# A change to a kernel

A Trainium2 kernel in Tile. Each change is traced through the code before it is run; then its result is given, and at the end why.

## The inputs

From the reference program:

~~~python
D_MODEL = 1024
BATCH = 1
SEQ = 256
DEPTH = 2
HEAD_DIM = 64
NSA_HEADS = 8
NSA_KV_HEADS = 2
NSA_GROUP = NSA_HEADS // NSA_KV_HEADS
MOBA_HEADS = 8
MIX_WIDTH = (NSA_HEADS + MOBA_HEADS) * HEAD_DIM
ROT_DIM = HEAD_DIM // 4
ROPE_THETA = 500000.0
CMP_LEN = 32
CMP_STRIDE = 16
CMP_HIDDEN = 256
SLC_BLOCK = 64
SLC_TOPN = 16
WINDOW = 512
MOBA_BLOCK = 256
MOBA_TOPK = 3
Q_BLOCK = 128
SLC_CHUNK = 128
MOBA_CHUNK = 32
D_FF = 2816
EPS = 1e-6
NEG = -1e30
FORCE_BONUS = 1e4
NSA_Q_COLS = NSA_HEADS * HEAD_DIM
NSA_KV_COLS = 3 * 2 * NSA_KV_HEADS * HEAD_DIM
NSA_GATE_COLS = NSA_HEADS * 3
MOBA_COLS = 3 * MOBA_HEADS * HEAD_DIM
IN_COLS = NSA_Q_COLS + NSA_KV_COLS + NSA_GATE_COLS + MOBA_COLS
RW_HEADS = 8
RW_HEAD_DIM = 64
RW_WIDTH = RW_HEADS * RW_HEAD_DIM
RW_DECAY_RANK = 64
RW_ICLR_RANK = 64
RW_GATE_RANK = 128
RW_COLS = 3 * RW_WIDTH + RW_DECAY_RANK + RW_ICLR_RANK + RW_GATE_RANK
RW_GN_EPS = 64e-5
RET_HEADS = 4
RET_QK_DIM = 64
RET_V_DIM = 128
RET_CHUNK = 128
def setup_inputs(seed=0):
    out = dict(first_inputs(seed))
    for name, value in second_inputs(seed + 1).items():
        if name != "x":
            out[name + "_2"] = value
    return out
def setup_inputs(seed=0):
    import zlib
    import numpy as np
    out = dict(_drawn_inputs(seed))
    spreads = {}
    factors = {'norm_ffn1': 3.579,
     'norm_mix': 4.318,
     'pos_ck': 8.0,
     'norm_ffn2': 4.128,
     'rw_w_up_2': 8.0,
     'rw_a0_2': 6.018,
     'rw_k_k_2': 4.867,
     'rw_k_a_2': 4.236,
     'rw_lnx_g_2': 5.402,
     'rw_lnx_b_2': 8.0,
     'sg_ln_g_2': 6.443,
     'sg_ln_b_2': 23.897,
     'ffn_conv_b_2': 4.942,
     'sg_b_2': 3.03}
    for name, (base, spread) in spreads.items():
        noise = np.random.default_rng([zlib.crc32(name.encode()), seed]).standard_normal(out[name].shape)
        drawn = base * np.exp(spread * noise) if base else spread * noise
        out[name] = __import__('jax').numpy.asarray(drawn.astype(out[name].dtype))
    for name, factor in factors.items():
        out[name] = (out[name] * factor).astype(out[name].dtype)
    return out
~~~

## The kernel

This version passes the check below. Parts that the changes do not touch are left out, as marked.

~~~python
import math
from contextlib import ExitStack
import numpy as np
import concourse.bass as bass
import concourse.tile as tile
from concourse import mybir
F32 = mybir.dt.float32
F32R = mybir.dt.float32r
BF16 = mybir.dt.bfloat16
U32 = mybir.dt.uint32
AF = mybir.ActivationFunctionType
ALU = mybir.AluOpType
AX = mybir.AxisListType
P = 128
D = 1024
S = 256
NT = 2
DFF = 2816
DEPTH = 2
KD = D // P
# ... lines 21 to 24 left out
EM05 = math.exp(-0.5)
NORMS = ["norm_ffn1", "norm_mix", "norm_ffn2", "norm1_g_2", "norm2_g_2"]
def constants():
# ... lines 28 to 43 left out
    c["rope1"] = rope(np.power(f(500000.0), -(np.arange(0, 16, 2, dtype=f) / f(16))))
    c["rope2"] = rope(f(1.0) / np.power(f(10000.0), np.linspace(0.0, 1.0, 32, dtype=f)))
    lg = np.log(1.0 - 2.0 ** (-5.0 - np.arange(4)))
    diff = i[None, :] - i[:, None]
    dec = np.where(diff[:, None] >= 0, np.exp(np.maximum(diff, 0)[:, None] * lg[None, :, None]), 0.0)
    c["rdec"] = (0.125 * dec).reshape(P, -1)
# ... lines 50 to 57 stand in the diff
    c["moff"] = strict * (i[:, None] // 32 < i[None] // 32)
    j = np.arange(64)
    c["pair"] = (i[:, None] // 64 == j[None] // 32) & (i[:, None] % 32 == j[None] % 32)
    off, cols, o = {}, [], 0
    for k, v in c.items():
        off[k] = (o, v.shape[1])
# ... lines 64 to 71 left out
def lay_out(inputs):
# ... lines 73 to 78 left out
    out["gains"] = np.concatenate(gs + [a["norm_final"].reshape(KD, P).T], 1)
    out["pos"] = np.concatenate(
        [a[n][l].reshape(16, P).T for l in range(DEPTH) for n in ("pos_ck", "pos_cv")], 1
    )
    conv = np.concatenate([a["ffn_conv_w_2"], a["ffn_conv_b_2"][:, None]], 1)
    out["conv"] = conv.reshape(DEPTH, 4, 44, P).transpose(0, 3, 2, 1).reshape(DEPTH, P, 176)
# ... lines 85 to 92 stand in the diff
        out[n] = a[n]
    return {k: np.ascontiguousarray(v) for k, v in out.items()}
class Meter:
# ... lines 96 to 98 left out
        self.data, self.used, self.slot, self.cut, self.rings, self.last, self.func = {}, {}, {}, {}, {}, 0.0, None
# ... lines 100 to 108 left out
    def of(self, aps):
        return max((self.data.get(self.key(a), 0.0) for a in aps), default=0.0)
# ... lines 111 to 168 left out
            setattr(self, k, Metered(getattr(nc, k), n, meter))
class Task:
    def __init__(self, gen, rank):
# ... lines 172 to 181 stand in the diff
PARTS, SKEW = 2, 2
class Builder:
    def __init__(self, tc, ctx, A, out):
        self.tc, self.A, self.out = tc, A, out
        self.meter = Meter()
        nc = self.nc = Engines(tc.nc, self.meter)
        self.cp = ctx.enter_context(tc.tile_pool(name="cp", bufs=1))
        self.wp = ctx.enter_context(tc.tile_pool(name="wp", bufs=NRAW))
        self.up = ctx.enter_context(tc.tile_pool(name="up", bufs=5))
# ... lines 191 to 194 left out
        self.plan, self.dma_next, self.high_next, self.split_next, self.take_next = [], 0, 0, 0, 0
# ... lines 196 to 198 left out
    def constants(self):
        nc, A = self.nc, self.A
        self.x = [self.cp.tile([P, D], F32, name=f"x{t}") for t in range(NT)]
        for x in self.x:
            self.meter.cut[x.tensor.name] = 512
# ... lines 204 to 216 stand in the diff
            nc.scalar.dma_start(self.cst, A["cst"][:, P:])
        self.begin(rest(), 0)
    def load_x(self, b):
        c = slice(b * 512, (b + 1) * 512)
        for t in range(NT):
            self.nc.sync.dma_start(self.x[t][:, c], self.A["x"][t * P:(t + 1) * P, c])
    def begin(self, gen, rank=0):
        self.tasks.append(Task(gen, rank))
        self.tasks.sort(key=lambda x: x.rank)
# ... lines 226 to 246 left out
    def tick(self, limit=3.0):
        m = self.meter
        end = m.t["PE"] + limit
        between = any(x.rank < 0 for x in self.tasks)
        if not between:
            self.fetch(self.lagged)
        while m.t["PE"] < end:
            late = m.t["DVE"] > m.t["PE"] + 5.0
            task = next((x for x in self.runnable() if x.ready <= m.t["PE"] and not (late and x.rank > 2)), None)
            if task is None:
                break
            self.step(task)
        if between:
            self.fetch(self.lagged, PACE)
        self.lagged = self.freed
    def need(self, cond):
        while not cond():
            r = self.runnable()
            now = self.meter.t["PE"]
            self.step(next((x for x in r if x.ready <= now), None) or min(r, key=lambda x: x.ready))
    def join(self):
        self.need(lambda: not self.tasks)
    def c(self, name):
        o, n = COFF[name]
        return self.cst[:, o - P:o - P + n]
# ... lines 272 to 277 stand in the diff
        self.meter.new(t, tag, bufs)
        return t
    def small(self, name, n, bufs=4):
        return self.sp.tile([P, n], F32, tag=f"{name}", bufs=bufs, name=name)
    def bcast(self, ap, n):
        return bass.AP(tensor=ap.tensor, offset=ap.offset, ap=[[0, P], [1, n]])
    def row(self, l, name, n=512, o=0):
        t = self.u(f"row_{name}")
        self.nc.sync.dma_start(t[:, :n], self.bcast(self.A["rows"][l, ROWS[name] + o:ROWS[name] + o + n], n))
        return t
# ... lines 288 to 304 left out
                h = self.wp.tile([P, 1024], F32R, tag="wh", bufs=NSPLIT, name="wh")
# ... lines 306 to 317 left out
                lo = self.wp.tile([P, 1024], F32R, tag="wl", bufs=NSPLIT, name="wl")
# ... lines 319 to 326 left out
    def take(self, k, n):
        i = self.take_next
        assert self.plan[i][1:] == (k, n)
        while i not in self.parts:
            self.fetch(max(self.lagged, i + 1 - NSPLIT), now=True)
        self.take_next += 1
        return self.parts.pop(i)
    def free(self):
        self.freed += 1
# ... lines 336 to 340 left out
        for k0 in range(0, kn, per):
# ... lines 342 to 346 left out
    def rows_of(self, w, r0, k, c0, n):
        return w[r0:r0 + k * P, c0:c0 + n].rearrange("(k p) f -> p k f", p=P)
    def mm3(self, out, ah, al, bh, bl, first, last, shared=False):
        mm = self.nc.tensor.matmul
        mm(out, ah, bh, start=first, stop=False, skip_group_check=shared)
        mm(out, ah, bl, start=False, stop=False, skip_group_check=shared)
        mm(out, al, bh, start=False, stop=last, skip_group_check=shared)
    def proj(self, xT, kn, n, evac, tag="ps", head=False):
        ps = [self.ps(f"pj{t}", tag) for t in range(NT)]
        per = max(1, 1024 // n)
        first = min(NSPLIT - 1, kn // per) if head else 1
        if head:
            self.need(lambda: self.ready_xT[0])
        k0 = 0
        while k0 < kn:
            W = []
            for t in range(NT):
                k = k0
                for i in range(first):
                    kk = min(per, kn - k)
                    if t == 0:
                        W.append(self.take(kk, n))
                    wh, wl = W[i]
                    for j in range(kk):
                        ah, al = xT(k, t)
                        self.mm3(ps[t][:, :n], ah, al, wh[:, j], wl[:, j], k == 0, k == kn - 1)
                        k += 1
                        if t == NT - 1 and j == kk - 1:
                            self.free()
                        if k == kn:
                            evac(t, ps[t])
                        self.tick()
            k0, first = k, 1
    def accum(self, hT, kn, after, scale=1.0, tail=NSPLIT - 1):
        acc = [None, None]
        W = {}
        def mm(k, t, bs=(0, 1)):
            ah, al = hT(k, t)
            if acc[t] is None:
                acc[t] = [self.ps(f"acc{t}{b}", ("ps", "pq")[t]) for b in range(2)]
            wh, wl = W[k]
            for b in bs:
                c = slice(b * 512, (b + 1) * 512)
                self.mm3(acc[t][b], ah, al, wh[:, 0, c], wl[:, 0, c], k == 0, k == kn - 1)
                if t == NT - 1 and b == 1:
                    self.free()
                self.tick()
# ... lines 394 to 408 left out
    def rstd_of(self, ss, n, eps, cols=1):
# ... lines 410 to 420 left out
    def mean_sq(self, t):
# ... lines 422 to 428 left out
        self.nc.gpsimd.tensor_tensor(r, v, self.mh[:, 0:1], ALU.pow)
        return r
    def new_xT(self):
        self.xh = self.cp.tile([P, KD, NT, P], F32R, tag="xh", name="xh")
        self.xl = self.cp.tile([P, KD, NT, P], F32R, tag="xl", name="xl")
        for x in (self.xh, self.xl):
            self.meter.cut[x.tensor.name] = P
        self.rstd = [None, None]
        self.ready_xT = [0, 0]
        self.factor = []
    def norm(self, t, gi, wide=False, outer=None):
        nc = self.nc
        F = "p (k f) -> p k f"
        for i in range(2):
            yield from self.have(t, i)
            pt = self.ps("pt")
            for k in range(4):
                c = slice(k * P, (k + 1) * P)
                nc.tensor.transpose(pt[:, c], self.half(t, i)[:, c], self.ident)
# ... lines 448 to 463 left out
        self.rstd[t] = r
        if wide:
            yield
            if not self.factor:
                self.factor.append(self.u("factor"))
            pt = self.ps("pt")
            nc.tensor.matmul(pt[:, :P], r.to_broadcast([P, P]), self.ident, start=True, stop=True)
            nc.scalar.copy(self.factor[0][:, t * P:(t + 1) * P], pt[:, :P])
    def xT(self, k, t):
        self.need(lambda: self.ready_xT[t] > k // 4)
        return self.xh[:, k, t], self.xl[:, k, t]
    def turned(self, name, src, m=512):
        pt = self.ps("pt")
        for k in range(m // P):
            self.nc.tensor.transpose(pt[:, k * P:(k + 1) * P], src[:, k * P:(k + 1) * P], self.ident)
# ... lines 479 to 484 left out
    def gated_plan(self, wa, a0, wb, b0, wd):
        for f0 in range(0, DFF, 2 * P):
            for k0 in (0, 4):
                for w, c0 in ((wa, a0), (wb, b0)):
                    self.plan.append((self.rows_of(w, k0 * P, 4, c0 + f0, 2 * P), 4, 2 * P))
        self.accum_plan(wd, 0, DFF // P)
    def gated(self, act, after, scale):
        hT, rstd, factor = {}, self.rstd, self.factor
        tags = ("ps", "pq", "px", "px", "ps", "pq", "px", "px", "ps", "px", "px")
        for i in range(DFF // P // 2):
            ps = [self.ps("cf", tags[i]) for half in range(2)]
            for k0 in (0, 4):
                for half in range(2):
                    self.need(lambda: min(self.ready_xT) > k0 // 4)
                    wh, wl = self.take(4, 2 * P)
                    xs = [[x[:, k0 + k].rearrange("p t f -> p (t f)") for x in (self.xh, self.xl)] for k in range(4)]
                    def mm(f, k, w, x, first=False, last=False):
                        self.nc.tensor.matmul(ps[half][:, f * S:(f + 1) * S], w[:, k, f * P:(f + 1) * P], x, start=first,
                                              stop=last, skip_group_check=True)
                    for f in range(2):
                        for k in range(4):
                            mm(f, k, wh, xs[k][0], k0 + k == 0 and f == 0)
                            mm(f, k, wh, xs[k][1])
                            if k % 2:
                                self.tick()
                    for f in range(2):
                        for k in range(4):
                            mm(f, k, wl, xs[k][0], last=k0 + k == KD - 1)
                            if f == 1 and k == 3:
                                self.free()
                            if k == 3:
                                self.tick()
            self.begin(self.activated(act, i, ps, hT, rstd, factor))
        def get(k, t):
            self.need(lambda: k // 2 in hT)
            o = k % 2 * S + t * P
            return [h[:, o:o + P] for h in hT[k // 2]]
        self.accum(get, DFF // P, after, scale)
    def activated(self, act, i, ps, hT, rstd, factor):
        nc = self.nc
        yield lambda: None not in rstd and factor
        yield factor
        R = factor[0][:, None, :S].to_broadcast([P, 2, S])
        u = []
        for half in range(2):
            u.append(self.u("up"))
            nc.vector.tensor_tensor(u[half].rearrange("p (f s) -> p f s", f=2), ps[half].rearrange("p (f s) -> p f s", f=2),
                                    R, ALU.mult)
        yield from act(i, u)
        yield
        nc.vector.tensor_tensor(u[0], u[0], u[1], ALU.mult)
        h, lo = self.u("h", F32R), self.u("hl", F32R)
        nc.scalar.copy(h, u[0])
        yield
        nc.vector.tensor_tensor(lo, u[0], h.bitcast(F32), ALU.subtract)
        hT[i] = h, lo
    def ffn(self, after):
# ... lines 542 to 569 left out
    def residual(self, t, b, acc, scale=1.0):
# ... lines 571 to 588 left out
    def transpose4(self, name, src):
        pt = self.ps("pt")
        for k in range(4):
            self.nc.tensor.transpose(pt[:, k * P:(k + 1) * P], src[:, k * P:(k + 1) * P], self.ident)
        o = self.u(name)
        self.nc.scalar.copy(o, pt)
        return o.rearrange("p (k f) -> p k f", f=P)
# ... lines 596 to 652 left out
                    pt = self.ps("pt")
# ... lines 654 to 660 left out
        for c0, n in ((512, 512), (1024, 280), (0, 512), (1816, 512), (1304, 512), (2328, 512)):
# ... lines 662 to 664 left out
        nc, A = self.nc, self.A
# ... lines 666 to 668 left out
            def evac(t, ps):
                r.append(self.u(name))
                nc.scalar.activation(r[t][:, :m or n], ps[:, :m or n], AF.Copy, scale=self.rstd[t])
                if then is not None:
                    then(t, ps, r[t])
# ... lines 674 to 697 left out
        kc, vc, qT, kh, kl, qst = [], [], [], [], [], {}
# ... lines 699 to 703 left out
                pt = self.ps("pt")
# ... lines 705 to 734 left out
            pt = self.ps("pt")
# ... lines 736 to 754 left out
                pt = self.ps("pt")
# ... lines 756 to 772 left out
                    out[t] = self.ps("pv", "pq")
# ... lines 774 to 820 left out
                    out[t] = self.ps("pv", "px")
# ... lines 822 to 841 left out
        def get(k, t):
            self.need(lambda: (k // 4, t) in oT)
            h, lo = oT[k // 4, t]
            return h[:, k % 4], lo[:, k % 4]
# ... lines 846 to 851 left out
                c = self.up.tile([P, 4, 256], F32, tag="kr", name="wc")
# ... lines 853 to 877 left out
        pt = self.ps("pt")
        for a in range(2):
            nc.tensor.matmul(pt[:, a * 64:(a + 1) * 64], hs[:, a * P:(a + 1) * P], self.c("pair"), start=True, stop=True)
        pv = pt[:, :P].rearrange("p (a i g n) -> p a i g n", a=2, i=2, g=2)
# ... lines 882 to 932 left out
            pt = self.ps("pt")
# ... lines 934 to 960 left out
    def scaled(self, name, ps, t, n=512, func=AF.Copy):
        self.need(lambda: self.rstd[t] is not None)
        o = self.u(name)
        self.nc.scalar.activation(o[:, :n], ps[:, :n], func, scale=self.rstd[t])
        return o
    def mixer2_plan(self, l):
        w_in, w_b = self.A["w_in_2"][l], self.A["w_branch_2"][l]
        def cols(c0, n=512):
            self.proj_plan(w_in, 0, KD, c0, n)
# ... lines 970 to 1004 stand in the diff
        def turn(b, t, y):
# ... lines 1006 to 1019 stand in the diff
            self.proj(self.xT, KD, 512, lambda t, ps: r.append(self.scaled(name, ps, t, 512, func)))
            return r
        qk, rv, rg = group("qk"), group("rv"), group("rg", AF.Silu)
        self.begin(self.retention(qk, rv, rg, lambda t, y: turn(1, t, y)), 4)
# ... lines 1024 to 1028 left out
        def branch(b, hf):
            def get(kk, t):
                self.need(lambda: (b, t) in yT)
                h, lo = yT[b, t]
                return h[:, kk], lo[:, kk]
            def evac(t, ps):
                g = gates[b, hf][t]
                nc.vector.tensor_tensor(g, ps, g, ALU.mult)
                if (hf, t) in G:
                    nc.gpsimd.tensor_tensor(G[hf, t], G[hf, t], g, ALU.add)
                else:
                    G[hf, t] = g
# ... lines 1041 to 1053 left out
        def get(kk, t):
            self.need(lambda: (kk // 4, t) in GT)
            h, lo = GT[kk // 4, t]
            return h[:, kk % 4], lo[:, kk % 4]
# ... lines 1058 to 1072 left out
        pr = self.ps("pr")
# ... lines 1074 to 1099 left out
                p = self.ps("py")
# ... lines 1101 to 1122 left out
        nc, A = self.nc, self.A
# ... lines 1124 to 1152 left out
    def heads(self, ap):
        return ap.rearrange("p (h d) -> p h d", d=64)
    def wide(self, ap, n=8):
        return ap[:, :, None].to_broadcast([P, n, 64])
    def rw_init(self, l, st):
        nc, A = self.nc, self.A
        wa = self.u("waup")
        nc.sync.dma_start(wa[0:64], A["rw_w_up_2"][l])
        nc.sync.dma_start(wa[64:128], A["rw_a_up_2"][l])
        gu = self.u("gup")
        nc.sync.dma_start(gu, A["rw_g_up_2"][l])
        st["wa"], st["gu"] = wa, gu
        st["m"] = [self.up.tile([P, 8, P], F32, tag="kr", name="mrb") for t in range(NT)]
        lm = [self.u("lm") for i in range(2)]
# ... lines 1167 to 1273 stand in the diff
        Ld = self.u("Ld").rearrange("p (y f) -> p y f", f=32)
        off = {}
        def rest(t, par, pv):
            off[t, par] = self.u("Lo").rearrange(F, f=P)
            tt(off[t, par], pv, self.c("moff")[:, None].to_broadcast([P, 4, P]), ALU.mult)
        late = None
        for t in range(NT):
            for par in range(2):
# ... lines 1282 to 1289 stand in the diff
                    c = slice(32 * blk, 32 * blk + 32)
                    nc.scalar.copy(Ld[c, s0:s0 + 4], pv[c, :, c])
                if late:
                    rest(*late)
                late = t, par, pv
# ... lines 1295 to 1298 left out
        Lc = self.up.tile([P, 32, 32], F32, tag="kr", name="Lc")
        src = sysd.rearrange("b y s t -> (b y) s t")
        for hf in range(2):
            nc.sync.dma_start(Lc[hf * 64:hf * 64 + 64], src)
# ... lines 1303 to 1363 stand in the diff
                yield
                c = slice(h * 64, (h + 1) * 64)
                self.narrow(pX[:, c], lm[:, 0:P], v[t][:, c])
                self.narrow(pY[:, c], lm[:, P:2 * P], v[t][:, c])
            X.append(self.u("X"))
# ... lines 1369 to 1372 left out
        st.update(mrb=mrb, X=X, Y=Y)
    def rw_chain(self, l, st, done):
        nc = self.nc
        mm = nc.tensor.matmul
        tt = nc.vector.tensor_tensor
        yield lambda: "Lc" in st
        yield [st["Lc"].rearrange("p s t -> p (s t)"), st["T"].rearrange("p c t -> p (c t)")]
        kr, off, T, Lc = (st[n] for n in ("kr", "off", "T", "Lc"))
# ... lines 1381 to 1389 left out
        nc.sync.dma_start(invd.rearrange("h b y c t -> (h b y) c t"), T)
        yield [invd]
        for blk in range(4):
            for hf in range(2):
# ... lines 1394 to 1401 stand in the diff
            per = 8 // PARTS
            for s in range(7 + SKEW * (PARTS - 1)):
# ... lines 1404 to 1417 left out
                for g, kind, r in now:
# ... lines 1419 to 1421 left out
                    else:
                        nc.scalar.copy(sa[r, c], ps[r, c])
                yield
            return sa
        S0 = None
        for t in range(NT):
# ... lines 1428 to 1434 stand in the diff
            if t == 0:
# ... lines 1436 to 1443 stand in the diff
                pv = pN.rearrange("p (j f) -> p j f", f=P)
                for b in (0, 64):
                    c = slice(b, b + 64)
                    tt(S0[c, :, c], pv[c, :, c], st["fs"][c, :, None].to_broadcast([64, 4, 64]), ALU.mult)
                yield
            pY = self.ps("pY")
            for j in range(4):
                for h in (2 * j, 2 * j + 1):
                    c = slice(h * 64, (h + 1) * 64)
                    self.narrow(pY[:, c], mrb[t][:, h], sa[:, c])
            tt(Y[t], pY, Y[t], ALU.add)
# ... lines 1455 to 1461 stand in the diff
    def group_norm(self, lnx, y, v, bonus, g, done):
        nc = self.nc
        tt = nc.vector.tensor_tensor
        heads, wide = self.heads, self.wide
        m = self.small("gm", 8)
# ... lines 1467 to 1470 left out
        sq, bv = self.u("gsq"), self.u("gbv")
# ... lines 1472 to 1494 left out
def emit(tc, A, out, upto=None):
    with ExitStack() as ctx:
# ... lines 1497 to 1499 left out
        phases = phase_list()
        if upto is not None:
            phases = phases[upto[0]:upto[1]]
        for kind, l, gi, w in phases:
# ... lines 1504 to 1511 left out
        rows = {}
        def gain(i):
            if i < len(phases) and phases[i][0] == "norm":
                rows[i] = b.gain_row(phases[i][3])
                if i + 1 < len(phases):
# ... lines 1517 to 1523 stand in the diff
                i += 1
            if i == len(phases):
                for h in range(2):
                    yield from b.have(t, h)
# ... lines 1528 to 1534 stand in the diff
            b.begin(before(i, t), -1 - i)
        gain(0)
# ... lines 1537 to 1541 left out
        for i, (kind, l, gi, w) in enumerate(phases):
# ... lines 1543 to 1562 left out
    A = {
        k: nc.dram_tensor(k, v.shape, mybir.dt.from_np(v.dtype), kind="ExternalInput").ap() for k, v in arrays.items()
    }
# ... lines 1566 to 1570 left out
~~~

## The check

Each version is built for the chip and then run in the instruction-level simulator with its race detector on. The run must end, and the outputs must be finite and agree with the reference within bounds. A version can fail by a data race, a semaphore race, a deadlock, NaN or inf, wrong values, a read of memory that it has not written, or a refusal by the build. The simulator fills memory that was never written with NaN and refuses most reads of bytes that still belong to an earlier tile. Tile gives a tile its slot at its first write; tiles of one tag take their slots in the order in which the code first writes them, while other ready work may be reordered; a deadlock over slots is found when the kernel is built. The race detector takes semaphore waits and drains, with what follows from them, as order. Queue order serves between TensorE's matmuls and transposes, except in the row-tile case below; on another engine it does not order a compute instruction's write after an earlier compute instruction's read, whatever the distance. It also counts as data races, when nothing orders them, two engines on one PSUM bank and 32-partition quadrant, reads included; two matmuls from different row tiles of one tiling mode into one bank and quadrant; and two Pool instructions in which different Q7 cores both read or both write the same 16 partitions, the cores being counted from each operand's start partition. A wait on an engine's compute instruction covers its earlier compute instructions. Most reads of SBUF or PSUM bytes last written under another tensor's name are refused, padding included.

## Change 1, to the kernel above

~~~diff
--- before.py
+++ after.py
@@ -50,8 +50,8 @@
     c["rkdec"] = 0.125 * np.exp((127.0 - i)[:, None] * lg[None])
     qd = np.exp((i + 1.0)[None] * lg[:, None])
     c["rqdec"] = np.stack([np.repeat(qd[2 * a : 2 * a + 2], 64, axis=0) for a in range(2)], 1).reshape(P, -1)
-    c["tri"] = -EM05 * ((i[:, None] <= i[None]).astype(f) - (i[:, None] <= 63))
-    c["fcol"] = -EM05 * np.stack([i >= 64, i <= 63], 1)
+    c["tri"] = -EM05 * ((i[:, None] < np.arange(P + 1)[None]).astype(f) - (i[:, None] <= 63))
+    c["hind"] = i[:, None] // 64 == np.arange(2)[None]
     incl = (i[:, None] <= i[None]).astype(f)
     strict = (i[:, None] < i[None]).astype(f)
     c["mk3"] = np.concatenate([incl, strict, incl], 1)
@@ -85,8 +85,9 @@
     out["ws"] = a["sg_w_s_2"].transpose(0, 3, 1, 2).reshape(DEPTH, P, 512)
     out["sb"] = a["sg_b_2"].transpose(0, 2, 1)
     out["rows"] = np.concatenate(
-        [a[n].reshape(DEPTH, -1) for n in ("rw_mu_2", "rw_w0_2", "rw_a0_2", "rw_k_k_2", "rw_k_a_2", "rw_r_k_2",
-                                           "rw_lnx_g_2", "rw_lnx_b_2", "sg_ln_g_2", "sg_ln_b_2")], 1)
+        [a[n].reshape(DEPTH, -1) for n in ("rw_w0_2", "rw_lnx_g_2", "rw_lnx_b_2", "sg_ln_g_2", "sg_ln_b_2")], 1)
+    out["rwc"] = np.concatenate(
+        [a[n].reshape(DEPTH, -1, P).transpose(0, 2, 1) for n in ("rw_mu_2", "rw_a0_2", "rw_k_k_2", "rw_k_a_2", "rw_r_k_2")], 2)
     for n in ("w_ffn1_gate", "w_ffn1_up", "w_ffn1_down", "w_in", "w_ck1", "w_ck2", "w_cv1", "w_cv2", "w_out",
               "w_ffn2_gate", "w_ffn2_up", "w_ffn2_down", "norm_final", "w_in_2", "rw_w_up_2", "rw_a_up_2",
               "rw_g_up_2", "w_branch_2", "w_out_2", "ffn_w_up_2", "ffn_w_down_2", "final_g_2"):
@@ -172,10 +173,11 @@
         self.gen, self.rank = gen, rank
         self.ready = 0.0
         self.cond = None
-ROWS = {"mu": 0, "w0": 1792, "a0": 2304, "k_k": 2816, "k_a": 3328, "r_k": 3840, "lnx_g": 4352, "lnx_b": 4864,
-        "ln_g": 5376, "ln_b": 5888}
+ROWS = {"w0": 0, "lnx_g": 512, "lnx_b": 1024, "ln_g": 1536, "ln_b": 2048}
+RWC = {"mu": (0, 14), "a0": (14, 4), "k_k": (18, 4), "k_a": (22, 4), "r_k": (26, 4)}
 RET, SG, GATE = 1792, 3328, 4352
-NUNIT = 38
+RW_GROUPS = (("wag", 1536, 256), ("k", 512, 512), ("r", 0, 512), ("v", 1024, 512))
+NUNIT = 37
 NRAW, NSPLIT, AHEAD, PACE = 5, 6, 4, 2.0
 LEAD = 1
 FIRST = 2
@@ -204,13 +206,13 @@
         self.ident = self.cp.tile([P, P], F32, name="ident")
         self.gains = self.cp.tile([P, (len(NORMS) * DEPTH + 1) * KD], F32, name="gains")
         self.cst = self.cp.tile([P, CST.shape[1] - P], F32, name="cst")
-        self.mh = self.cp.tile([P, 8], F32, name="mh")
+        self.mh = self.cp.tile([P, 16], F32, name="mh")
         self.dbd = self.cp.tile([P, 16, P], F32, name="dbd")
         self.load_x(0)
         nc.scalar.dma_start(self.ident, A["cst"][:, 0:P])
         nc.scalar.dma_start(self.gains, A["gains"])
         nc.vector.memset(self.mh, -0.5)
-        nc.scalar.copy(self.small("warm", 8, 1), self.mh)
+        nc.scalar.copy(self.small("warm", 16, 1), self.mh)
         nc.gpsimd.memset(self.dbd, 0.0)
         def rest():
             yield lambda: self.take_next >= 4
@@ -272,6 +274,8 @@
     def u(self, name, dt=F32, n=512):
         t = self.up.tile([P, n], dt, tag="u", bufs=NUNIT, name=name)
         return t
+    def pairs(self, name, n=P):
+        return self.u(name, n=4 * n).rearrange("p (e t f) -> p e t f", e=2, t=NT)
     def ps(self, name, tag="px"):
         bufs = 4 if tag == "px" else 2
         t = self.pp.tile([P, 512], F32, tag=tag, bufs=bufs, name=name)
@@ -970,35 +974,61 @@
         def branch(b):
             for hf in range(2):
                 self.proj_plan(w_b[b], 0, 4, hf * 512, 512)
-        cols(1536, 256)
-        for c0 in (512, 0, 1024, RET, RET + 512, RET + 1024, SG + 512, SG):
+        for _, c0, n in RW_GROUPS:
+            for c in range(c0, c0 + n, 2 * P):
+                for k0 in (0, 4):
+                    self.plan.append((self.rows_of(w_in, k0 * P, 4, c, 2 * P), 4, 2 * P))
+        for c0 in (RET, RET + 512, RET + 1024, SG + 512, SG):
             cols(c0)
         for b in (1, 2, 0):
             cols(GATE + b * D)
             cols(GATE + b * D + 512)
             branch(b)
         self.accum_plan(self.A["w_out_2"][l], 0, KD)
-    def shifted_mix(self, l, st, name, c0, n, eng):
+    def mixed(self, l, st, name, c0, n):
         nc = self.nc
-        p = []
-        prev = [self.u("prev") for t in range(NT)]
-        mu = self.row(l, "mu", n, c0)
-        nc.gpsimd.memset(prev[0][0:1, :n], 0.0)
-        def evac(t, ps):
-            p.append(self.scaled(name, ps, t, n))
-            nc.sync.dma_start(prev[t][1:P, :n], p[t][0:P - 1, :n])
-            if t == 0:
-                nc.sync.dma_start(prev[1][0:1, :n], p[0][P - 1:P, :n])
-        self.proj(self.xT, KD, n, evac, ("ps", "pq")[name == "k"], name == "wag")
-        def mix():
-            for t in range(NT):
-                yield [prev[t]]
-                eng.tensor_tensor(prev[t][:, :n], prev[t][:, :n], p[t][:, :n], ALU.subtract)
-                eng.tensor_tensor(prev[t][:, :n], prev[t][:, :n], mu[:, :n], ALU.mult)
-                eng.tensor_tensor(p[t][:, :n], p[t][:, :n], prev[t][:, :n], ALU.add)
-            yield
-            st[name] = p
-        self.begin(mix(), 0)
+        rstd, factor = self.rstd, self.factor
+        done = st.setdefault("mixed", [])
+        m = []
+        def mix(i, ps):
+            f0 = c0 // P + 2 * i
+            yield lambda: None not in rstd and factor
+            yield factor
+            R = factor[0][:, None, :S].to_broadcast([P, 2, S])
+            u, o = self.u("up"), self.pairs(name)
+            uv, ov = (x.rearrange(v, e=2) for x, v in ((u, "p (e s) -> p e s"), (o.rearrange("p e t f -> p (e t f)"), "p (e s) -> p e s")))
+            nc.vector.tensor_tensor(uv, ps.rearrange("p (e s) -> p e s", e=2), R, ALU.mult)
+            done.append(name)
+            yield
+            for e in range(2):
+                nc.scalar.activation(ov[:, e], uv[:, e], AF.Copy, scale=st["omu"][:, f0 + e:f0 + e + 1])
+            yield
+            for e in range(2):
+                nc.vector.scalar_tensor_tensor(ov[:, e, 1:], uv[:, e, :-1], st["mu"][:, f0 + e:f0 + e + 1], ov[:, e, 1:],
+                                               ALU.mult, ALU.add)
+            m.append(o)
+            yield
+            if len(m) == n // (2 * P):
+                st[name] = m
+        for i in range(n // (2 * P)):
+            at = st["banks"] = st.get("banks", -1) + 1
+            self.need(lambda: len(done) > at - 4)
+            ps = self.ps("pj", ("ps", "pq")[at % 2])
+            for k0 in (0, 4):
+                self.need(lambda: min(self.ready_xT) > k0 // 4)
+                wh, wl = self.take(4, 2 * P)
+                xs = [[x[:, k0 + k].rearrange("p t f -> p (t f)") for x in (self.xh, self.xl)] for k in range(4)]
+                for f in range(2):
+                    c = slice(f * S, (f + 1) * S)
+                    w = slice(f * P, (f + 1) * P)
+                    for k in range(4):
+                        for j, (a, b) in enumerate(((wh, xs[k][0]), (wh, xs[k][1]), (wl, xs[k][0]))):
+                            nc.tensor.matmul(ps[:, c], a[:, k, w], b, start=k0 + k + f + j == 0,
+                                             stop=k0 + k == KD - 1 and j == 2, skip_group_check=True)
+                        if k == 3 and f == 1:
+                            self.free()
+                        self.tick()
+            self.begin(mix(i, ps), 0)
     def mixer2(self, l, after):
         nc, A = self.nc, self.A
         yT = {}
@@ -1006,14 +1036,12 @@
             yT[b, t] = yield from self.turned("yT", y)
         st = {}
         self.rw_init(l, st)
-        self.shifted_mix(l, st, "wag", 1536, 256, nc.vector)
-        self.begin(self.rw_ranks(l, st), 1)
-        self.shifted_mix(l, st, "k", 512, 512, nc.vector)
-        self.begin(self.rw_keys(l, st), 1)
-        self.shifted_mix(l, st, "r", 0, 512, nc.gpsimd)
-        self.begin(self.rw_queries(l, st), 2)
-        self.shifted_mix(l, st, "v", 1024, 512, nc.gpsimd)
-        self.begin(self.rw_products(l, st), 2)
+        then = {"wag": (self.rw_ranks, 1), "k": (self.rw_keys, 1), "r": (self.rw_queries, 2), "v": (self.rw_products, 2)}
+        for group_of in RW_GROUPS:
+            self.mixed(l, st, *group_of)
+            work, rank = then[group_of[0]]
+            self.begin(work(l, st), rank)
+        self.need(lambda: len(st["mixed"]) == 7)
         self.begin(self.rw_chain(l, st, lambda t, y: turn(0, t, y)), 2)
         def group(name, func=AF.Copy):
             r = []
@@ -1167,107 +1195,113 @@
         for m in st["m"] + lm:
             nc.gpsimd.memset(m, 0.0)
         st["lm"] = [m[:, o:o + 2 * P] for m in lm for o in (0, 2 * P)]
-        for n in ("w0", "a0", "k_k", "k_a"):
-            st[n] = self.row(l, n)
+        st["w0"] = self.row(l, "w0")
+        c = self.small("rwc", 30, 2)
+        nc.sync.dma_start(c, A["rwc"][l])
+        for n, (o, w) in RWC.items():
+            st[n] = c[:, o:o + w]
+        one = self.small("rwo", 26, 2)
+        nc.gpsimd.tensor_scalar(one[:, 0:14], st["mu"], -1.0, 1.0, ALU.mult, ALU.add)
+        nc.gpsimd.tensor_scalar(one[:, 14:18], st["k_a"], -1.0, 1.0, ALU.mult, ALU.add)
+        hr = one[:, 18:26].rearrange("p (j e) -> p j e", e=2)
+        for e in range(2):
+            nc.gpsimd.tensor_scalar(hr[:, :, e], st["r_k"], self.c("hind")[:, e:e + 1], None, ALU.mult)
+        st.update(omu=one[:, 0:14], oka=one[:, 14:18], hr=hr)
     def rw_ranks(self, l, st):
         nc = self.nc
         mm = nc.tensor.matmul
         tt = nc.vector.tensor_tensor
-        wT = []
         yield lambda: "wag" in st
-        for t in range(NT):
-            pt = self.ps("pt")
-            for i in range(2):
-                nc.tensor.transpose(pt[:, i * P:(i + 1) * P], st["wag"][t][:, i * P:(i + 1) * P], self.ident)
-            w = self.u("wT")
-            nc.scalar.activation(w[0:64, :P], pt[0:64, :P], AF.Tanh)
-            nc.scalar.copy(w[64:128, :P], pt[64:128, :P])
-            nc.scalar.activation(w[:, P:2 * P], pt[:, P:2 * P], AF.Sigmoid)
-            wT.append(w)
-        yield
+        w = st["wag"][0]
+        nc.scalar.activation(w[0:64, 0], w[0:64, 0], AF.Tanh)
+        nc.scalar.activation(w[:, 1], w[:, 1], AF.Sigmoid)
+        yield [w]
         sig, a, g = [], [], []
         for t in range(NT):
             pz, pa = self.ps("pz"), self.ps("pa")
-            mm(pz, wT[t][0:64, :P], st["wa"][0:64], start=True, stop=True)
-            mm(pa, wT[t][64:128, :P], st["wa"][64:128], start=True, stop=True)
+            mm(pz, w[0:64, 0, t], st["wa"][0:64], start=True, stop=True)
+            for e in range(2):
+                c = (2 * t + e) * P
+                mm(pa[:, e * S:(e + 1) * S], st["wa"][64:128, c:c + P], w[64:128, 0].rearrange("p t f -> p (t f)"), start=True,
+                   stop=True)
             sig.append(self.u("sig"))
             tt(sig[t], pz, st["w0"], ALU.add)
-            a.append(self.u("a"))
-            tt(a[t], pa, st["a0"], ALU.add)
+            a.append(self.pairs("a"))
+            for e in range(2):
+                nc.scalar.activation(a[t][:, e].rearrange("p t f -> p (t f)"), pa[:, e * S:(e + 1) * S], AF.Sigmoid,
+                                     bias=st["a0"][:, 2 * t + e:2 * t + e + 1])
             yield
         for t in range(NT):
             nc.scalar.activation(sig[t], sig[t], AF.Sigmoid)
-            nc.scalar.activation(a[t], a[t], AF.Sigmoid)
-        yield
-        pf = self.ps("pf")
-        for i in range(4):
-            for t in range(NT):
-                mm(pf[:, i:i + 1], sig[t][:, i * P:(i + 1) * P], self.c("fcol")[:, t:t + 1], start=t == 0, stop=t == 1)
+        yield
+        E, I = [self.pairs("E", P + 1) for _ in range(2)], [self.pairs("I", P + 1) for _ in range(2)]
+        for t in range(NT):
+            for q in range(2):
+                pl = self.ps("pl")
+                for e in range(2):
+                    c = (2 * q + e) * P
+                    mm(pl[:, e * S:e * S + P + 1], sig[t][:, c:c + P], self.c("tri"), start=True, stop=True)
+                pv = pl.rearrange("p (e f) -> p e f", e=2)[:, :, 0:P + 1]
+                nc.scalar.activation(I[q][:, :, t], pv, AF.Exp, scale=-1.0)
+                nc.scalar.activation(E[q][:, :, t], pv, AF.Exp)
+            yield
         fs = self.small("fs", 4, 2)
-        pl = []
-        for t in range(NT):
-            pl.append(self.ps("pl"))
-            mm(pl[t], self.c("tri"), sig[t], start=True, stop=True)
-            nc.vector.scalar_tensor_tensor(sig[t], sig[t], EM05, pl[t], ALU.mult, ALU.add)
-        yield
-        pin, pinv, pex = [], [], sig
-        nc.scalar.activation(fs, pf[:, :4], AF.Exp)
-        for t in range(NT):
-            pin.append(self.u("pin"))
-            pinv.append(self.u("pinv"))
-            nc.scalar.activation(pinv[t], pl[t], AF.Exp, scale=-1.0)
-            nc.scalar.activation(pex[t], sig[t], AF.Exp)
-            nc.scalar.activation(pin[t], pl[t], AF.Exp)
-        st.update(a=a, g=g, fs=fs, pin=pin, pinv=pinv, pex=pex)
+        for q in range(2):
+            nc.gpsimd.tensor_tensor(fs[:, 2 * q:2 * q + 2], E[q][:, :, 0, P], I[q][:, :, 1, 0], ALU.mult)
+        st.update(a=a, g=g, fs=fs, E=E, I=I)
         yield
         for t in range(NT):
             pg = self.ps("pg")
-            mm(pg, wT[t][:, P:2 * P], st["gu"], start=True, stop=True)
+            mm(pg, w[:, 1, t], st["gu"], start=True, stop=True)
             g.append(self.u("g"))
             nc.scalar.copy(g[t], pg)
             yield
     def rw_keys(self, l, st):
         nc = self.nc
+        mm = nc.tensor.matmul
         tt, stt = nc.vector.tensor_tensor, nc.vector.scalar_tensor_tensor
         yield lambda: "k" in st
         k = st["k"]
-        kk, n2, sq = [], [], []
-        for t in range(NT):
-            kk.append(self.u("kk"))
-            tt(kk[t], k[t], st["k_k"], ALU.mult)
-        yield
-        for t in range(NT):
-            sq.append(self.u("sq"))
-            nc.scalar.activation(sq[t], kk[t], AF.Square)
-        yield
-        for t in range(NT):
-            n = self.small("n2", 8)
-            n2.append(n)
-            nc.vector.tensor_reduce(n, self.heads(sq[t]), AX.X, ALU.add)
-            nc.vector.tensor_scalar_max(n, n, 1e-24)
-            nc.gpsimd.tensor_tensor(n, n, self.mh, ALU.pow)
-        yield
-        for t in range(NT):
-            tt(self.heads(kk[t]), self.heads(kk[t]), self.wide(n2[t]), ALU.mult)
-        yield lambda: "pex" in st
-        a, pinv, pex = st["a"], st["pinv"], st["pex"]
-        yield pinv + pex
-        kr, BT, KT, Kh = [], [], [], []
-        bh = []
-        for t in range(NT):
-            bh.append(self.u("bh"))
-            stt(bh[t], pinv[t], -1.0, a[t], ALU.mult, ALU.mult)
-            tt(bh[t], bh[t], kk[t], ALU.mult)
-            tt(pex[t], kk[t], pex[t], ALU.mult)
-        yield
-        for t in range(NT):
-            BT.append(self.transpose4("BT", bh[t]))
-            x = self.up.tile([P, 4, 2, P], F32, tag="kr", name="kr")
+        flat = "p t f -> p (t f)"
+        sq, kk = [], []
+        for q in range(2):
+            sq.append(self.pairs("sq"))
+            for e in range(2):
+                nc.scalar.activation(sq[q][:, e], k[q][:, e], AF.Square, scale=st["k_k"][:, 2 * q + e:2 * q + e + 1])
+        yield
+        pn = self.ps("pn")
+        for t in range(NT):
+            for j in range(4):
+                mm(pn[:, t * 8 + 2 * j:t * 8 + 2 * j + 2], sq[j // 2][:, j % 2, t], self.c("hind"), start=True, stop=True)
+        n = self.small("n2", 16, 2)
+        nc.vector.tensor_scalar_max(n, pn[:, :16], 1e-24)
+        nc.gpsimd.tensor_tensor(n, n, self.mh, ALU.pow)
+        yield
+        for q in range(2):
+            pr = self.ps("pr")
+            kk.append(self.pairs("kk"))
+            for e in range(2):
+                for t in range(NT):
+                    for z in range(2):
+                        o = t * 8 + 4 * q + 2 * e + z
+                        mm(pr[64 * z:64 * z + 64, e * S + t * P:e * S + (t + 1) * P], n[:, o:o + 1].to_broadcast([P, 64]),
+                           self.ident, start=True, stop=True)
+            for e in range(2):
+                stt(kk[q][:, e].rearrange(flat), k[q][:, e].rearrange(flat), st["k_k"][:, 2 * q + e:2 * q + e + 1],
+                    pr[:, e * S:(e + 1) * S], ALU.mult, ALU.mult)
+            yield
+        yield lambda: "E" in st
+        a, E, I = st["a"], st["E"], st["I"]
+        yield [a[1], E[1], I[1]]
+        kr, BT, KT = [], [], []
+        for q in range(2):
+            bh = self.pairs("bh")
+            BT.append(bh)
+            stt(bh, I[q][:, :, :, 1:], -1.0, a[q], ALU.mult, ALU.mult)
+            tt(bh, bh, kk[q], ALU.mult)
+            x = self.up.tile([P, 2, NT, 2, P], F32, tag="kr", name="kr")
             kr.append(x)
-            pt = self.ps("pt")
-            for i in range(4):
-                nc.tensor.transpose(pt[:, i * P:(i + 1) * P], pex[t][:, i * P:(i + 1) * P], self.ident)
-            nc.scalar.copy(x[:, :, 0], pt.rearrange("p (k f) -> p k f", f=P))
+            tt(x[:, :, :, 0], kk[q], E[q][:, :, :, :P], ALU.mult)
             yield
         F = "p (k f) -> p k f"
         sysd = self.dp.tile([4, 16, 32, 32], F32, name="sysd")
@@ -1282,8 +1316,8 @@
                 b = 64 * par
                 pL = self.ps("pL")
                 for j in range(4):
-                    nc.tensor.matmul(pL[:, j * P:(j + 1) * P], BT[t][b:b + 64, j], kr[t][b:b + 64, j, 0],
-                                     start=True, stop=True)
+                    mm(pL[:, j * P:(j + 1) * P], BT[j // 2][b:b + 64, j % 2, t], kr[j // 2][b:b + 64, j % 2, t, 0],
+                       start=True, stop=True)
                 s0 = (t * 2 + par) * 4
                 pv = pL.rearrange(F, f=P)
                 for blk in range(4):
@@ -1303,61 +1337,69 @@
         nc.gpsimd.memset(Lc.rearrange("p s t -> p (s t)")[:, 0::33], 1.0)
         T = self.u("T").rearrange("p (c t) -> p c t", c=16)
         nc.sync.dma_start(T, self.A["unit"].rearrange("p (c t) -> p c t", c=16))
-        st.update(kr=kr, BT=BT, Bh=bh, off=off, Lc=Lc, T=T)
-        for t in range(NT):
-            sq, kh = self.u("sq"), self.u("kh")
-            stt(sq, a[t], -1.0, st["k_a"], ALU.add, ALU.mult)
-            stt(k[t], sq, 1.0, k[t], ALU.add, ALU.mult)
-            tt(kh, k[t], pinv[t], ALU.mult)
-            Kh.append(kh)
-            yield
-        for t in range(NT):
-            KT.append(self.transpose4("KT", Kh[t]))
-            yield
-        st.update(KT=KT, Kh=Kh)
+        st.update(kr=kr, BT=BT, off=off, Lc=Lc, T=T)
+        for q in range(2):
+            c = self.pairs("c")
+            for e in range(2):
+                j = 2 * q + e
+                nc.scalar.activation(c[:, e], a[q][:, e], AF.Identity, scale=st["k_a"][:, j:j + 1], bias=st["oka"][:, j:j + 1])
+            tt(k[q], k[q], c, ALU.mult)
+            KT.append(self.pairs("KT"))
+            tt(KT[q], k[q], I[q][:, :, :, 1:], ALU.mult)
+            yield
+        st["KT"] = KT
+        for name, of in (("Kh", KT), ("Bh", BT)):
+            st[name] = self.tokens_on_partitions(name, of, 0)
+            yield
+    def tokens_on_partitions(self, name, of, t):
+        pt = self.ps("pt")
+        for j in range(4):
+            self.nc.tensor.transpose(pt[:, j * P:(j + 1) * P], of[j // 2][:, j % 2, t], self.ident)
+        o = self.u(name)
+        self.nc.scalar.copy(o, pt)
+        return o
     def rw_queries(self, l, st):
         nc = self.nc
-        tt = nc.vector.tensor_tensor
         yield lambda: "r" in st and "kr" in st
-        r, pin, kr = st["r"], st["pin"], st["kr"]
-        bonus = []
-        for t in range(NT):
-            tt(pin[t], r[t], pin[t], ALU.mult)
-        yield
-        for t in range(NT):
-            pt = self.ps("pt")
-            for i in range(4):
-                nc.tensor.transpose(pt[:, i * P:(i + 1) * P], pin[t][:, i * P:(i + 1) * P], self.ident)
-            nc.scalar.copy(kr[t][:, :, 1], pt.rearrange("p (k f) -> p k f", f=P))
+        r, E, kr = st["r"], st["E"], st["kr"]
+        for q in range(2):
+            nc.vector.tensor_tensor(kr[q][:, :, :, 1], r[q], E[q][:, :, :, 1:], ALU.mult)
             yield
         st["queries"] = True
-        yield lambda: "mrb" in st
+        yield lambda: "KT" in st
         k = st["k"]
-        r_k = self.row(l, "r_k")
-        for t in range(NT):
-            nc.gpsimd.tensor_tensor(r[t], r[t], k[t], ALU.mult)
-            nc.gpsimd.tensor_tensor(r[t], r[t], r_k, ALU.mult)
-        yield
-        for t in range(NT):
-            bs = self.small("bs", 8)
-            nc.vector.tensor_reduce(bs, self.heads(r[t]), AX.X, ALU.add)
-            bonus.append(bs)
-        st["bonus"] = bonus
+        for q in range(2):
+            nc.gpsimd.tensor_tensor(r[q], r[q], k[q], ALU.mult)
+        yield r
+        pb = self.ps("pb")
+        for t in range(NT):
+            for j in range(4):
+                nc.tensor.matmul(pb[:, t * 8 + 2 * j:t * 8 + 2 * j + 2], r[j // 2][:, j % 2, t], st["hr"][:, j], start=True,
+                                 stop=True)
+        bs = self.small("bs", 16, 2)
+        nc.vector.tensor_copy(bs, pb[:, :16])
+        st["bonus"] = [bs[:, t * 8:t * 8 + 8] for t in range(NT)]
     def rw_products(self, l, st):
         nc = self.nc
         mm = nc.tensor.matmul
-        yield lambda: "v" in st and "Kh" in st and "queries" in st
-        kr, BT, KT, v, mrb = (st[n] for n in ("kr", "BT", "KT", "v", "m"))
+        yield lambda: "v" in st
+        v = []
+        for t in range(NT):
+            v.append(self.tokens_on_partitions("vt", st["v"], t))
+            yield
+        st["vt"] = v
+        yield lambda: "KT" in st and "queries" in st
+        kr, BT, KT, mrb = (st[n] for n in ("kr", "BT", "KT", "m"))
         mk = self.c("mk3").bitcast(U32)
         X, Y = [], []
         for t in range(NT):
             m = mrb[t]
             pX, pY = self.ps("pX", "pq"), self.ps("pY", "pq")
             for h in range(8):
-                b, j = 64 * (h % 2), h // 2
+                b, q, e = 64 * (h % 2), h // 4, h // 2 % 2
                 pM = self.ps("pM")
-                mm(pM[:, 0:P], BT[t][b:b + 64, j], kr[t][b:b + 64, j, 1], start=True, stop=True)
-                mm(pM[:, P:3 * P], KT[t][b:b + 64, j], kr[t][b:b + 64, j].rearrange("p z f -> p (z f)"), start=True, stop=True)
+                mm(pM[:, 0:P], BT[q][b:b + 64, e, t], kr[q][b:b + 64, e, t, 1], start=True, stop=True)
+                mm(pM[:, P:3 * P], KT[q][b:b + 64, e, t], kr[q][b:b + 64, e, t].rearrange("p z f -> p (z f)"), start=True, stop=True)
                 lm = st["lm"][h % 4]
                 nc.vector.copy_predicated(m[:, h], mk[:, 0:P], pM[:, 0:P])
                 nc.vector.copy_predicated(lm, mk[:, P:3 * P], pM[:, P:3 * P])
@@ -1394,8 +1436,8 @@
                 p0 = 32 * blk + 16 * hf
                 nc.sync.dma_start(self.dbd[p0:p0 + 16, :, 32 * blk:32 * blk + 32], invd[hf, blk].rearrange("y c t -> c y t"))
         yield
-        yield lambda: "mrb" in st and "bonus" in st
-        v, mrb, X, Y = (st[n] for n in ("v", "mrb", "X", "Y"))
+        yield lambda: "mrb" in st and "bonus" in st and "Bh" in st
+        v, mrb, X, Y = (st[n] for n in ("vt", "mrb", "X", "Y"))
         def substitute(t):
             sa = self.u("sa")
             nc.gpsimd.memset(sa, 0.0)
@@ -1428,7 +1470,7 @@
             if t:
                 pX = self.ps("pX")
                 for j in range(4):
-                    mm(pX[:, j * P:(j + 1) * P], kr[t][:, j, 0], S0[:, j], start=True, stop=True)
+                    mm(pX[:, j * P:(j + 1) * P], kr[j // 2][:, j % 2, t, 0], S0[:, j], start=True, stop=True)
                 tt(X[t], pX, X[t], ALU.add)
                 yield
             sa = yield from substitute(t)
@@ -1436,8 +1478,8 @@
                 pN = self.ps("pN")
                 for j in range(4):
                     c = slice(j * P, (j + 1) * P)
-                    mm(pN[:, c], st["Kh"][0][:, c], v[0][:, c], start=True, stop=False)
-                    mm(pN[:, c], st["Bh"][0][:, c], sa[:, c], start=False, stop=True)
+                    mm(pN[:, c], st["Kh"][:, c], v[0][:, c], start=True, stop=False)
+                    mm(pN[:, c], st["Bh"][:, c], sa[:, c], start=False, stop=True)
                 s0 = self.u("S0")
                 nc.gpsimd.memset(s0, 0.0)
                 S0 = s0.rearrange("p (j f) -> p j f", f=P)
@@ -1455,7 +1497,7 @@
             if t:
                 pY2 = self.ps("pY2")
                 for j in range(4):
-                    mm(pY2[:, j * P:(j + 1) * P], kr[t][:, j, 1], S0[:, j], start=True, stop=True)
+                    mm(pY2[:, j * P:(j + 1) * P], kr[j // 2][:, j % 2, t, 1], S0[:, j], start=True, stop=True)
                 tt(Y[t], pY2, Y[t], ALU.add)
             yield
             self.begin(self.group_norm(lnx, Y[t], v[t], st["bonus"][t], st["g"][t], lambda y, t=t: done(t, y)), 3)
@@ -1517,7 +1559,7 @@
                     b.both_gains(phases[i + 1][2])
         def before(i, t):
             if i + 1 < len(phases) and phases[i][0] == "norm":
-                yield from b.norm(t, phases[i + 1][2], phases[i + 1][0] in ("ffn", "conv"), rows[i])
+                yield from b.norm(t, phases[i + 1][2], phases[i + 1][0] != "mix1", rows[i])
                 return
             if i < len(phases) and phases[i][0] == "norm":
                 yield from b.row_norm(t, rows[i])
@@ -1528,7 +1570,7 @@
                     b.nc.sync.dma_start(out[t * P:(t + 1) * P, h * 512:(h + 1) * 512], b.half(t, h))
                 return
             kind, l, gi, w = phases[i]
-            yield from b.norm(t, gi, kind in ("ffn", "conv"))
+            yield from b.norm(t, gi, kind != "mix1")
         def enter(i, t):
             if t == 0 and any(ph[0] != "norm" for ph in phases[i:]):
                 b.new_xT()
~~~

### Trace

1. The diff by hunk.
- Constants: `tri` becomes [128,129], `fcol` goes, `hind` [128,2] arrives.
- Inputs: `rows` shrinks to five names; `rwc` [DEPTH,128,30] is new.
- Tables: `RW_GROUPS`; `NUNIT` 38 to 37.
- `mh` and `warm` grow to 16 columns.
- `pairs` is a view of a tag-`u` tile.
- `mixer2_plan`: 256-column, 4-row-block pieces for the four groups.
- `mixed` replaces `shifted_mix`: channel-major, banks `ps`/`pq` in turn.
- `rw_init`, `rw_ranks`, `rw_keys`, `rw_queries`, `rw_products`, `rw_chain`: channel-major operands indexed [q][:, e, t]; `tokens_on_partitions` is new.
- `emit`: `norm` is wide for every kind except `mix1`.

2. Tables. `i < s'` for s' = 0..128 gives the exclusive sum at s' = s and the inclusive sum at s' = s+1. So `E[..., :P]` is the old `pex`, `E[..., 1:]` the old `pin`, and `I[..., 1:]` the old `pinv`. For `fs`: `E[q][:, :, 0, P]` is exp(-EM05·sum over i>=64) of tile 0, and `I[q][:, :, 1, 0]` is exp(-EM05·sum over i<=63) of tile 1. Their product equals the exponential of the two removed `fcol` terms. Equal.

3. `rwc` columns: 1792/128 = 14 for mu, then 4×4, total 30; `RWC` offsets 0, 14, 18, 22, 26 agree. `ROWS` offsets step by 512 in the order of the new concatenation. Good.

4. Space. `pairs("E", P + 1)` asks for 4·129 = 516 floats, 2064 bytes, and the slot takes the tag's maximum. With 32-byte padding that is 2080·37 = 76960, against 2048·38 = 77824 before: 864 bytes freed. Added: `mh` 32, `warm` 32, `cst` one net column (at most 32), `rwc` 2·128 and `rwo` 2·128. That totals 608. `n2` and `bs` go from 8×4 to 16×2, unchanged; `kr` stays at 1024 floats. It fits.

5. Plan against takes. The plan adds, per 256 columns, two entries (4, 256): 2+4+4+4 = 14. `mixed` runs 1+2+2+2 = 7 blocks with two `take(4, 2 * P)` each, 14, in the same order. `free()` fires at k==3, f==1, once per take. Counts agree.

6. Accumulation in `mixed`. `start=k0 + k + f + j == 0` is true only on the first matmul of the bank. The Trainium skill's PSUM page says `first_mm` clears the bits of the whole 2 KiB bank over the written quadrants, and a later matmul overwrites where the bit is clear. All outputs have M = 128, so columns 256..511 are overwritten at f=1, j=0, k0=0 and then added to. The f=0 half keeps its bits. Correct.

7. Banks. Blocks 0..6 alternate `ps`, `pq`; at = 4 waits for `len(done) > 0`, and at = 6 for `> 2`. `done` grows after the DVE read of a bank is emitted. The mixes share rank 0 and begin in block order, so block 4 finds a released slot of `ps`. `need(len == 7)` precedes the chain. `pX`/`pY` in `pq` come after "v" is in `st`, when all v blocks are evacuated. No cycle seen.

8. The shift. `ov[:, e]` = omu·u, then `ov[:, e, 1:]` += mu·`uv[:, e, :-1]`. Token 0 keeps omu·u, which is the old zero predecessor. Token 128 takes token 127, since s runs over both tiles. The operand updated in place has identical in and out patterns. f0 = 12 for wag, 4+2i for k, matching mu's chunks. Fine.

9. Does `R` read a half of `factor` not yet written? `norm` sets `self.rstd[t] = r`, yields, then writes its half; the guard `None not in rstd and factor` can hold after tile 0's half alone. `gated` has the same guard, but its first block runs 96 matmuls before `activated` begins; here `mix` begins after 48. The second 24 come after `ready_xT` of both tiles exceeds 1. The norm tasks have negative rank and go first whenever ready; only the latency of `r` opens the window. `mix` would have to begin before tile 1's `rstd` is available. Lines 448-463 and `step` are left out, so this cannot be closed; it remains a possibility, not a finding.

10. `rw_ranks`. `w[0:64, 0, t]` is K=64 against `wa[0:64]`, giving token-major `pz`. `wa[64:128, c:c+P]` with `w[64:128, 0]` gives [128, 256] channel-major `pa`, chunk 2t+e, and bias column 2t+e of a0. Row tiles 0 and 64 write different tiles, `pz` and `pa`, so two banks. `pl` columns 0..128 and 256..384 lie in one bank. `Tanh` on partitions 0..63 and `Sigmoid` on e=1 match the old split. Sound.

11. `rw_keys` norms. `pn[:, t*8+2j+z]` sums squares over 64 channels for head 2j+z. Sixteen starts clear bits, not data, and nothing accumulates across them. `n` [128,16] pairs with `mh` [128,16], memset whole. `pr[64z:...]` broadcasts n of column t·8+4q+2e+z, head 2(2q+e)+z. Both z use all 128 rows and differ in column tile only; queue order serves there. The stt has one PSUM tensor input. `mean_sq` slices `mh[:, 0:1]`; other uses are left out.

12. Key products. bh = -I·a·kk; c = a·k_a + 1 - k_a through `Identity` with per-partition scale and bias, the old 1+(a-1)k_a. `KT` = k·c·I. `tokens_on_partitions(..., 0)` yields token-major Kh and Bh for tile 0, the only tile that the `if t == 0` block reads. The new chain condition includes "Bh", set last. Closed.

13. Queries and products. `hr[:, j, e]` = r_k·hind, so `pb` gives the per-head bonus; k is already updated because "KT" is awaited. `kr[q][b:b+64, e, t]` flattens z to the same [kk | r] pair that `mk3` masks, with q = h//4, e = h//2%2. `vt` replaces v in X, Y and the chain. Correct indices.

14. `u` pressure. The new path drops `prev`, four rows, `wT`, the second Kh and one wag tile; it adds `factor`, `vt` and `up`. At the KT point kk is dead and wag and sig are finished. One slot fewer is covered as far as the printed lines show.

15. Pool work: the new `tensor_scalar`, `pow` and multiply instructions read SBUF only, all from start partition 0, so each Q7 core keeps its own 16 partitions.

16. Weighing: no certain fault. The riskiest new access is the `factor` read in `mix`, guarded by `yield lambda: None not in rstd and factor` and by the norm tasks' lower rank, with a narrower time margin than in `gated`. If it failed, it would be a read of unwritten bytes. Slot pressure comes second. The forecast is a pass.

Verdict before the run: it passes the check (chance of passing: 69 in 100).

### Result

The version read memory that it had not written, or went out of bounds.

~~~text
RuntimeError: Attempt to read data for sbuf tensor factor_11043 (id: 1738) accessed memory that's potentially conflicting with
  - h_9242 (line 275, 
~~~

## Trying a fix

Step 9 found it: the message, cut after "(line 275, ", names `factor_11043` as read over bytes of `h_9242`; line 275 is `u`'s allocation, for `h`. Publishing `self.rstd[t]` only after `norm`'s copy makes both guards, in `mix` and `activated`, wait for both halves.

~~~diff
--- before.py
+++ after.py
@@ -466,5 +466,4 @@
         if outer is not None:
             nc.gpsimd.tensor_tensor(r, r, ro, ALU.mult)
-        self.rstd[t] = r
         if wide:
             yield
@@ -474,4 +473,5 @@
             nc.tensor.matmul(pt[:, :P], r.to_broadcast([P, P]), self.ident, start=True, stop=True)
             nc.scalar.copy(self.factor[0][:, t * P:(t + 1) * P], pt[:, :P])
+        self.rstd[t] = r
     def xT(self, k, t):
         self.need(lambda: self.ready_xT[t] > k // 4)
~~~

`None not in rstd` now implies that both copies into `factor` were emitted, so every read of its 256 columns follows their writes. `scaled` merely waits longer, and the norm that is not wide sets `rstd` in the same step as before. No tile is added. The remaining risks are a changed order of slots among the 37 units and a later fault that the first stop hid; a pass is likelier. Chance of passing: 77 in 100.

The patched version passed the check.

The pass confirms that every read of `factor` now has both copies ahead of it; it does not test the two guards apart, and the patched version was not run on a chip. The patch cures the fault and keeps all of change 1. That `scaled` "merely waits longer" does not hold for its one printed call: `group` is reached after `self.need(lambda: len(st["mixed"]) == 7)`, when every `mix` has passed its guard and both entries of `rstd` stand. The message as printed does not name the reading instruction, and `step` is left out, so the exact order of the tasks in the failing run is not shown.

## Why change 1 failed

A read is ordered after the writes that stand before it in the code. A guard over a read of both parts of a tile filled in two steps must therefore stand for both emitted writes. The old guard held after both `rstd` entries and one copy, and `yield factor` did not ask for the second half. In `gated` only timing protected the same guard before the change: its first block runs 96 matmuls before `activated` begins, against 48 in `mixed`.

A chip would be harmed (not run): the multiply is emitted before the missing copy, so nothing makes it wait for that copy, and one token tile is scaled by stale `h` values.

The trace in hindsight. Step 9 reached the place and quoted the guard, then left it as "a possibility, not a finding", and step 16 forecast a pass. Step 9's remark that norm tasks go first whenever ready is true, but step 16 then counted their lower rank as a guard of the read. The printed scheduler denies that as a protection: `tick` takes the first task with `x.ready <= m.t["PE"]`, and `need` does the same before falling back on the smallest `ready`. A norm task still waiting is passed over whatever its rank, and `mix` may run. Step 9's own count, 48 against 96, showed that the change cut the margin.

Step 16's second concern, slot pressure, is not a fault shown by any run: the patched version passes with `NUNIT = 37` left alone. The sums in steps 3 to 5 recount correctly. Step 14's list of dropped tiles is short: the `mu` rows and the second `Bh` tile also leave tag `u`. Step 11's "Sixteen starts" is a miscount: the loops over `t` and `j` give eight matmuls into `pn`, of two columns each; its conclusion, that nothing accumulates across them, stands.

To carry over. When a new consumer reuses a readiness guard over a tile filled in parts by generator tasks, check that the guard holds only once the writes of every part read have been emitted, since a value set before a `yield` says nothing of a write after it, and task rank does not order a task that is not ready.
